# A change to a kernel

A Trainium2 kernel in raw Bass. Each change is traced through the code before it is run; then its result is given, and at the end why.

## The inputs

From the reference program:

~~~python
D_MODEL = 1024
BATCH = 1
SEQ = 512
DEPTH = 1
N_ATTN_HEADS = 8
HEAD_DIM = 64
ATTN_WIDTH = N_ATTN_HEADS * HEAD_DIM
N_CONV_GROUPS = 8
CONV_GROUP_DIM = 64
CONV_WIDTH = N_CONV_GROUPS * CONV_GROUP_DIM
CONV_KSIZE = 3
D_FF = 2816
Q_BLOCK = 128
N_SUBLAYERS = 3
N_MOD = 3
EPS = 1e-6
FFN_RES_WEIGHT = 0.5
MIX_IN_WIDTH = 3 * CONV_WIDTH + 3 * ATTN_WIDTH + 2 * D_MODEL
CHUNK = 64
PLE_DIM = 256
GMLP_GROUPS = 8
GMLP_GROUP_DIM = 128
GMLP_WIDTH = GMLP_GROUPS * GMLP_GROUP_DIM
GMLP_BLOCK = 128
FOX_HEADS = 16
FOX_HEAD_DIM = 64
FOX_WIDTH = FOX_HEADS * FOX_HEAD_DIM
CONV_WIDTH_2 = 3
N_BRANCH = 2
IN_COLS = 2 * GMLP_WIDTH + 3 * FOX_WIDTH + FOX_HEADS + N_BRANCH * D_MODEL
_drawn_inputs = setup_inputs
def setup_inputs(seed=0):
    out = dict(first_inputs(seed))
    for name, value in second_inputs(seed + 1).items():
        if name != "x":
            out[name + "_2"] = value
    return out
def setup_inputs(seed=0):
    import zlib
    import numpy as np
    out = dict(_drawn_inputs(seed))
    spreads = {}
    factors = {'norm1_g': 8.0,
     'norm2_g': 6.278,
     'b_merge': 8.0,
     'norm3_g': 45.82,
     'norm_mix_g_2': 4.313,
     'gmlp_ln_g_2': 8.0,
     'gmlp_ln_b_2': 8.0,
     'norm_ffn_g_2': 12.215,
     'conv_b_2': 12.459,
     'norm_ple_g_2': 200.0,
     'norm_final_g_2': 22.534,
     'gmlp_b_s_2': 3.014,
     'p_2': 8.0,
     'w_ple_2': 8.0,
     'w_ple_gate_2': 8.0}
    for name, (base, spread) in spreads.items():
        noise = np.random.default_rng([zlib.crc32(name.encode()), seed]).standard_normal(out[name].shape)
        drawn = base * np.exp(spread * noise) if base else spread * noise
        out[name] = __import__('jax').numpy.asarray(drawn.astype(out[name].dtype))
    for name, factor in factors.items():
        out[name] = (out[name] * factor).astype(out[name].dtype)
    return out
~~~

## The kernel

This version passes the check below. Parts that the changes do not touch are left out, as marked.

~~~python
from contextlib import ExitStack
import numpy as np
from concourse import mybir
ACT = mybir.ActivationFunctionType
ALU = mybir.AluOpType
F32 = mybir.dt.float32
F32R = mybir.dt.float32r
BF16 = mybir.dt.bfloat16
P = 128
T = 512
D = 1024
ND = D // P
NFF = 22
HALF = NFF // 2
NB = T // P
EPS = 1e-6
# ... lines 17 to 22 stand in the diff
for _name, _n in (
    ("norm1_g", 8), ("norm2_g", 8), ("norm3_g", 8), ("final_g", 8),
    ("norm_mix_g_2", 8), ("norm_ffn_g_2", 8), ("norm_ple_g_2", 8), ("norm_final_g_2", 8),
    ("gmlp_ln_g_2", 8), ("b_ada", 72), ("b_merge", 16), ("conv_w", 12), ("conv_w_2", 132),
    ("conv_b_2", 44),
# ... lines 28 to 37 left out
class Queue:
# ... lines 39 to 42 left out
    def wait(self, *tokens):
        for sem, value in tokens:
            if self.seen.get(id(sem), 0) < value:
                self.seen[id(sem)] = value
                self.prog.append((None, sem.handle, value))
    def do(self, fn, sig=True):
        if not sig:
            self.prog.append((fn, None, 0))
            return None
        self.prog.append((fn, self.sem.handle, 1))
        return self.sem.bump(1)
    def dma(self, fn, sem):
        self.prog.append((fn, sem.handle, 16))
        return sem.bump(16)
# ... lines 57 to 66 left out
        self.name, self.hi, self.lo = name, hi, lo
        self.tok_h, self.tok_l, self.slot = tok_h, tok_l, slot
class Pair:
    def __init__(self, hi, lo, n):
        self.hi, self.lo = hi, lo
        self.tok_h = [[None, None] for _ in range(n)]
        self.tok_l = [[None, None] for _ in range(n)]
    def set(self, k, th, tl):
        self.tok_h[k] = [th, th]
        self.tok_l[k] = [tl, tl]
# ... lines 77 to 83 left out
HALVES = (slice(0, T // 2), slice(T // 2, T))
def block_kernel(nc, io):
# ... lines 86 to 89 left out
    def semaphore(name):
        return Sem(ctx.enter_context(nc.semaphore(name)))
    at = 0
    hres = sb("hres", [P, ND, T], F32, at); at += 16 * KB
    u_hi = sb("u_hi", [P, ND, T], F32R, at); at += 16 * KB
    u_lo = sb("u_lo", [P, ND, T], F32R, at); at += 16 * KB
    w_raw = [sb(f"w_raw{i}", [P, 1024], F32, at + 4 * KB * i) for i in range(N_RAW)]; at += 4 * KB * N_RAW
# ... lines 97 to 109 left out
    gmul = const("gmul_t", [P, 3 * ND], F32)
# ... lines 111 to 116 left out
    negone = const("negone_t", [P, P], F32)
    negtri_r = const("negtri_r", [P, P], F32R)
    negone_r = const("negone_r", [P, P], F32R)
    ones = const("ones_t", [P, 1], F32)
    one_row = const("one_row", [1, P], F32)
    eps = const("eps_t", [P, 1], F32)
    eps2 = const("eps2_t", [P, 1], F32)
    rt = const("rt_t", [P, NB], F32)
    inv = const("inv_t", [P, NB], F32)
    rt2 = const("rt2_t", [P, NB], F32)
    inv2 = const("inv2_t", [P, NB], F32)
    b_f = const("b_f_t", [16, 1], F32)
# ... lines 129 to 135 left out
    cact = const("cact_t", [P, D], F32)
    arena = (cat + 63) // 64 * 64
    assert base + arena + 86 * KB <= nc.sbuf_usable_end, base + arena + 86 * KB - nc.sbuf_usable_end
    def ar(name, shape, dt, kb):
        return sb(name, shape, dt, arena + int(kb * KB))
    sq = [ar(f"sq{i}", [P, T], F32, 64 + 2 * i) for i in range(2)]
    sq2 = [ar(f"sqb{i}", [P, T], F32, 76 + 2 * i) for i in range(2)]
# ... lines 143 to 154 stand in the diff
    ff_a = [ar(f"ff_a{i}", [P, T], F32, 50 + 2 * i) for i in range(3)]
    ff_c = [ar(f"ff_c{i}", [P, T], F32, 56 + 2 * i) for i in range(3)]
    q_a = ar("q_a", [P, 4, T], F32, 0)
    k_a = ar("k_a", [P, 4, T], F32, 8)
    v_a = ar("v_a", [P, NB, T], F32, 16)
# ... lines 160 to 186 left out
    e_t = ar("e_t", [P, ND, P], F32, 16)
    ws = ar("ws", [P, ND, P], F32, 20)
# ... lines 189 to 198 left out
    ple = ar("ple", [P, ND, T], F32, 44)
    sg_t = [ar(f"sg_t{i}", [P, T], F32, 60 + 2 * i) for i in range(2)]
    out_t = ar("out_t", [P, ND, T], F32, 0)
    bank = [ctx.enter_context(nc.psum_tensor(f"bank{i}", [P, T], F32)) for i in range(8)]
    bank_free = [[] for _ in range(8)]
    ncs = nc.dram_tensor("ncs_scratch", [16, T], F32, kind="Internal").ap()
    ple_d = nc.dram_tensor("ple_scratch", [P, ND, T], F32, kind="Internal").ap()
    e_d = nc.dram_tensor("e_scratch", [P, ND, P], F32, kind="Internal").ap()
    sp = Queue(None)
    pe = Queue(semaphore("s_pe"))
    act = Queue(semaphore("s_act"))
    dve = Queue(semaphore("s_dve"))
    pool = Queue(semaphore("s_pool"))
    def mm(out, lhsT, rhs, start, stop, sig=False):
        return pe.do(lambda e: e.matmul(out, lhsT, rhs, start=start, stop=stop, skip_group_check=True), sig)
    def tr(out, in_, sig=False):
        return pe.do(lambda e: e.transpose(out, in_, ident[:, :]), sig)
    def actv(out, in_, func, **kw):
        return act.do(lambda e: e.activation(out, in_, func, **kw))
    def tt(out, a, b, op, q=dve):
        return q.do(lambda e: e.tensor_tensor(out, a, b, op))
    def stt(out, a, s, b, op0, op1):
        return dve.do(lambda e: e.scalar_tensor_tensor(out, a, s, b, op0, op1))
    def ts(out, a, s1, s2, op0, op1=None):
        if op1 is None:
            return dve.do(lambda e: e.tensor_scalar(out, a, s1, s2, op0=op0))
        return dve.do(lambda e: e.tensor_scalar(out, a, s1, s2, op0=op0, op1=op1))
    def recip(out, a):
        return dve.do(lambda e: e.reciprocal(out, a))
    def fill(q, ap, value):
        return q.do(lambda e: e.memset(ap, value))
    def copy(out, a):
        return dve.do(lambda e: e.tensor_copy(out, a))
    def table(i):
        act.do(lambda e: e.add_instruction(mybir.InstLoadActFuncSet(
            name=nc.get_next_instruction_name(), engine=mybir.EngineType.Activation, ins=[], outs=[],
            act_func_set_id=i)), sig=False)
    def f32(ap):
        return ap.bitcast(F32)
# ... lines 238 to 252 stand in the diff
    mod_tok = {}
    def weight(name, src, n=1024):
        stream.append(("w", name, src, n))
    def ada(col):
        stream.append(("a", col, io["w_ada"][col], D))
    def load_next():
        i = st["load"]
# ... lines 260 to 293 stand in the diff
                return
            prep_next()
    def take(name):
        if st["take"] >= len(ready):
            pump()
        t = ready[st["take"]]
        st["take"] += 1
        assert t.name == name, (t.name, name)
        return t
    def release(tile, tok):
        split_free[tile.slot] = [tok]
    class Banks:
        def __init__(self, ids):
            self.ids, self.i = ids, 0
        def next(self):
            b = self.ids[self.i % len(self.ids)]
            self.i += 1
            return b
    def open_bank(b):
        pe.wait(*bank_free[b])
        bank_free[b] = None
    def one(b, piece, part, rhs, half, start, stop):
        kc, tile, col = piece
        c = FULL if half is None else HALVES[half]
        w = (tile.lo if part == 1 else tile.hi)[:, col:col + P]
        x = (rhs.lo if part == 2 else rhs.hi)[:, kc, c]
        toks = (rhs.tok_l if part == 2 else rhs.tok_h)[kc]
        pe.wait(tile.tok_l if part == 1 else tile.tok_h)
        pe.wait(*(toks if half is None else toks[half:half + 1]))
        return mm(bank[b][:, c], w, x, start, stop, sig=stop)
    def single(b, pieces, rhs, half=None, tail=0):
        open_bank(b)
        cut = len(pieces) - tail
        order = [(p, part) for part in (0, 1, 2) for p in pieces[:cut]]
# ... lines 328 to 330 left out
    class Outer:
        def __init__(self, outs, rhs):
            self.outs, self.rhs = outs, rhs
            for b, _ in outs:
                open_bank(b)
        def chunk(self, k, half=None):
            toks = []
            for b, pieces in self.outs:
                for part in (0, 2, 1):
                    start = k == 0 and part == 0 and half != 1
                    stop = k == len(pieces) - 1 and part == 1
                    t = one(b, pieces[k], part, self.rhs, half, start, stop)
                toks.append(t)
            self.toks = toks
# ... lines 345 to 349 left out
    def chunks(tile, n=ND, col=0):
        return [(k, tile, col + P * k) for k in range(n)]
# ... lines 352 to 360 left out
    def natural(names, lhs, banks, evac):
        bs = [banks.next() for _ in range(NB)]
        for b in bs:
            open_bank(b)
        toks = [None] * NB
        for j, name in enumerate(names):
            tile = take(name)
            for x in range(2):
                k = 2 * j + x
                for i, b in enumerate(bs):
                    for part in (0, 2, 1):
# ... lines 372 to 376 left out
                        t = mm(bank[b][:, :], a, w, k == 0 and part == 0, k == 2 * len(names) - 1 and part == 1,
                               sig=end)
                        if end:
                            toks[i] = t
# ... lines 381 to 383 left out
        for i, (b, tok) in enumerate(zip(bs, toks)):
            evac(i, b, tok)
    def drain(gen):
        for _ in gen:
            pass
    def weave(main, steps, per, skip=0):
        due = float(skip)
        alive = True
        for s in [[]] + steps:
            for f in s:
                f()
            while alive and due >= 1:
                due -= 1
                try:
                    next(main)
                except StopIteration:
                    alive = False
            due += per
        drain(main)
    h_tok = [[None, None] for _ in range(ND)]
    ssq_last = [[None, None], [None, None]]
# ... lines 405 to 411 stand in the diff
        for x in range(2 if fold else 1):
            kw = {"scale": vec("final_g", d)} if x else {}
            if d == 0:
                act.wait(*ssq_free[x])
                t = actv(ssq[x][:, c], hres[:, d, c], ACT.Square, **kw)
                ssq_last[x] = [t, t]
                continue
            s = d % 2
            dst = (sq, sq2)[x][s][:, c]
            for h in hs:
# ... lines 422 to 429 stand in the diff
            else:
                for h in hs:
                    last_sq[x][h] = t
    def sums(half, fold=False):
        out = bank[6 + half]
        open_bank(6 + half)
        pe.wait(set_tok)
        first = True
        groups = [[(ssq[0], ones, 0)], [(sq[1], ones, 0)]]
        if fold:
            groups[0] += [(ssq[1], ones, 2), (ssq[0], eps, 2)]
            groups[1] += [(sq2[1], ones, 2), (sq[1], eps, 2)]
        for late, group in enumerate(groups):
            for x in range(2 if fold else 1):
                pe.wait((last_sq if late else ssq_last)[x][half])
            for i in range(2):
                c = 256 * half + P * i
                for tile, w, col in group:
                    end = late == 1 and i == 1 and (tile, w, col) == group[-1]
                    t = mm(out[:, 256 + col + i:257 + col + i], tile[:, c:c + P], w[:, :], first, bool(late), sig=end)
                    first = False
        for x in range(2 if fold else 1):
            sq_free[x][1][half] = [t]
            ssq_free[x] = [t]
        return t
    def inverse(half, tok, fold=False):
        b = 6 + half
        c = slice(2 * half, 2 * half + 2)
        act.wait(tok)
        t2 = None
        if fold:
            t = actv(rt2[:, c], bank[b][:, 258:260], ACT.Sqrt, scale=1.0 / D, bias=eps2[:, :])
            dve.wait(t)
            t2 = recip(inv2[:, c], rt2[:, c])
        t = actv(rt[:, c], bank[b][:, 256:258], ACT.Sqrt, scale=1.0 / D, bias=eps[:, :])
        dve.wait(t)
        t = recip(inv[:, c], rt[:, c])
        return t2 if fold else t, t
    def spread(half, col, toks, start):
        b = 6 + half
        pe.wait(id_tok, *toks)
        for i in range(2):
            w = col[:, 2 * half + i:2 * half + i + 1].to_broadcast([P, P])
            t = mm(bank[b][:, P * i:P * (i + 1)], w, ident[:, :], start and i == 0, True, sig=i == 1)
        return t
    class Normed:
# ... lines 476 to 486 left out
        def high(self, d):
            c, s = HALVES[self.half], d % 4
            dve.wait(self.inv_tok, h_tok[d][self.half], *u0_free[s])
            x = u0[s][:, :]
            self.tx = stt(x, hres[:, d, c], self.gain(d), bank[6 + self.half][:, 0:256], ALU.mult, ALU.mult)
            act.wait(self.tx, *self.free)
            dst = self.u.hi[:, d, c]
# ... lines 494 to 500 left out
        def low(self, d):
            c, s = HALVES[self.half], d % 4
            x, hi = u0[s][:, :], f32(self.u.hi[:, d, c])
            dve.wait(self.u.tok_h[d][self.half], *self.free)
# ... lines 505 to 512 left out
    def last_halves(last, rhs, banks, evac, fold=False):
        table(SQRT)
        for d, pieces, _ in last:
# ... lines 516 to 541 left out
    def boundary(last, rhs, banks, evac, gain, shift, names, fold=False):
# ... lines 543 to 546 left out
        for d, b, tok in ends:
            evac(d, b, tok, 1)
        tiles = [take(x) for x in names]
        bs = [banks.next() for _ in tiles]
# ... lines 551 to 567 left out
        for t, tok in zip(tiles, p.toks):
# ... lines 569 to 575 left out
    def swiglu(m, bg, tg, bu, tu, s):
        act.wait(tg, *s_free[s])
        t1 = actv(ff_s[s][:, :], bank[bg][:, :], ACT.Silu)
        bank_free[bg] = [t1]
        dve.wait(t1, tu, *a_free[s])
        t2 = tt(ff_a[s][:, :], ff_s[s][:, :], bank[bu][:, :], ALU.mult)
        bank_free[bu] = [t2]
        s_free[s] = [t2]
        return t2
    def conv_into(dst, b, tok, m):
# ... lines 586 to 588 left out
        for k in (1, 0):
            n = 2 - k
            dve.wait(t)
            t = stt(dst[:, n:T], bank[b][:, 0:T - n], w[k], dst[:, n:T], ALU.mult, ALU.add)
        bank_free[b] = [t]
        return t
    def convglu(m, bg, tg, bu, tu, s):
        act.wait(*s_free[s])
        t1 = conv_into(ff_s[s][:, :], bg, tg, m)
        act.wait(*c_free[s])
        t2 = conv_into(ff_c[s][:, :], bu, tu, NFF + m)
# ... lines 600 to 602 left out
        t2 = tt(ff_a[s][:, :], ff_s[s][:, :], ff_c[s][:, :], ALU.mult)
        s_free[s] = c_free[s] = [t2]
        return t2
    def ffn_tiles(tag, w_gu, w_dn, first=0, between=lambda: None):
        for h in range(2):
            for m in range(HALF * h, HALF * (h + 1)):
                if m >= first:
                    weight(f"{tag}g{m}", io[w_gu][m])
                    weight(f"{tag}u{m}", io[w_gu][NFF + m])
                between()
            for d in range(ND):
# ... lines 614 to 620 stand in the diff
                m = HALF * h + i
                b2, t2 = list(bs[2 * m:2 * m + 2]), list(toks[2 * m:2 * m + 2])
                for x in "gu"[len(b2):]:
                    t = take(f"{tag}{x}{m}")
                    b = banks.next()
                    tok = finish(single(b, chunks(t), u))
                    release(t, tok)
                    b2.append(b)
                    t2.append(tok)
                s = m % 3
                t = glue(m, b2[0], t2[0], b2[1], t2[1], s)
                th, tl = split_to(act_hi[:, i, :], act_lo[:, i, :], ff_a[s][:, :], t, act_free[0])
# ... lines 633 to 639 stand in the diff
                pieces = [(k, ta, P * k) for k in range(6)] + [(6 + k, tb, P * k) for k in range(5)]
                if h == 1 and d == ND - 1:
                    return [(d, pieces, (ta, tb))], a
                b = banks.next()
                tok = finish(single(b, pieces, a, tail=1 if d == 0 else 0))
                release(ta, tok)
                release(tb, tok)
                evac(h, d, b, tok)
                if h == 0 or d < ND - 2:
                    pump()
            act_free[0] = (tok,)
    def last_dense(names, rhs, banks, evac):
        tiles = [take(x) for x in names[:3]]
        bs = [banks.next() for _ in tiles]
        p = Outer([(b, chunks(t)) for b, t in zip(bs, tiles)], rhs)
        for k in range(ND):
            p.chunk(k)
        for i, (b, t, tok) in enumerate(zip(bs, tiles, p.toks)):
            release(t, tok)
            evac(i, b, tok)
        pump()
        drain(dense([(i, names[i]) for i in range(3, 6)], rhs, banks, evac))
        tiles = [take(x) for x in names[6:]]
        return [(6 + i, chunks(t), (t,)) for i, t in enumerate(tiles)]
    def residual(d, b, tok, half, col=None):
        c = FULL if half is None else HALVES[half]
        dve.wait(tok, *(h_tok[d] if half is None else h_tok[d][half:half + 1]))
        if col is None:
            t = tt(hres[:, d, c], bank[b][:, c], hres[:, d, c], ALU.add)
        else:
            t = stt(hres[:, d, c], bank[b][:, c], col, hres[:, d, c], ALU.mult, ALU.add)
        bank_free[b] = [t]
        for h in ((0, 1) if half is None else (half,)):
            h_tok[d][h] = t
    def mod_col(s, n, d):
        return (3 * s + n) * ND + d
    first_cols = [mod_col(0, n, d) for d in range(ND) for n in (0, 1)]
    ada_left = [mod_col(s, n, d) for s, n in ((0, 2), (1, 0), (1, 1), (1, 2), (2, 0), (2, 1), (2, 2))
                for d in range(ND)]
    def some_ada():
        if ada_left:
            ada(ada_left.pop(0))
    weight("pt", io["pt"])
# ... lines 683 to 698 stand in the diff
    for k in range(4):
        weight(f"mv{k}", io["w_mix_v"][k])
    for c in range(4):
        for j in (8 + c, 4 + c, c):
            weight(f"m{j}", io["w_mix"][j])
            some_ada()
    for j in range(24, 32):
        weight(f"m{j}", io["w_mix"][j])
        some_ada()
    for j in range(4):
        weight(f"co{j}", io["w_co"][j])
    for j in range(4):
        weight(f"ao{j}", io["w_ao"][j])
    for j in range(32, 40):
        weight(f"m{j}", io["w_mix"][j])
    for j in range(ND):
        weight(f"wo{j}", io["w_o1"][j])
    assert not ada_left
    ffn_tiles("2", "w_gu_2", "w_dn_2")
    for j in range(16, 20):
        weight(f"n{j}", io["w_in"][j])
    for x in range(2):
        for k in range(4):
            weight(f"nz{x}{k}", io["w_in_z"][x, k])
# ... lines 723 to 733 left out
    for j in range(8):
        weight(f"ng{j}", io["w_in_g"][j])
    for j in range(8):
        weight(f"ba{j}", io["w_ba"][j])
    for j in range(8):
        weight(f"bb{j}", io["w_bb"][j])
    for j in range(8, 16):
        weight(f"ng{j}", io["w_in_g"][j])
    for j in range(8):
        weight(f"xo{j}", io["w_o2"][j])
    ffn_tiles("3", "w_gu_3", "w_dn_3")
    for j in range(8):
        weight(f"pg{j}", io["w_pg"][j])
    in_sems = []
    def load(q, dst, src, *waits):
        q.wait(*waits)
        s = semaphore(f"s_in{len(in_sems)}")
        in_sems.append(s)
        return q.dma(lambda e: e.dma_start(dst, src), s)
    c_tok = load(act, cact[:, :], io["c"].to_broadcast([P, D]))
    vec_tok = load(act, vecs[:, :], io["vecs"])
    id_tok = load(act, ident[:, :], io["ident"])
    load_next()
    load_next()
    for i in range(4):
# ... lines 759 to 779 stand in the diff
    pool.wait(t)
    mask_tok = pool.do(lambda e: e.affine_select(mask_b[:, :], mask_b[:, :], [[-1, P]], ALU.is_ge, 1e30,
                                                 base=0, channel_multiplier=1))
    t = fill(pool, mask1_b[:, :], 0.0)
    pool.wait(t)
    mask1_tok = pool.do(lambda e: e.affine_select(mask1_b[:, :], mask1_b[:, :], [[1, P]], ALU.is_gt, -1e30,
                                                  base=0, channel_multiplier=-1))
    act.wait(set_tok, c_tok)
    c_tok = actv(cact[:, :], cact[:, :], ACT.Silu)
    dve.wait(vec_tok, c_tok)
    act.wait(vec_tok)
# ... lines 791 to 799 stand in the diff
    ple_tok = []
    def embed(d):
        b = banks.next()
        w = wt[d // 4]
        tok = finish(single(b, chunks(w, 2, 256 * (d % 4)), pt))
        if d % 4 == 3:
# ... lines 806 to 857 stand in the diff
        dve.wait(mod_tok[c])
        return stt(dst, mod[:, c:c + 1], 1.0, vec(f"norm{s + 1}_g", d), ALU.add, ALU.mult)
    def gains(s):
        for d in range(ND):
            t = gain_of(s, d)
        dve.wait(t)
        return lambda d: gmul[:, ND * s + d:ND * s + d + 1]
    def shifts(s):
        def one(d):
            c = mod_col(s, 0, d)
            act.wait(mod_tok[c])
            dve.wait(mod_tok[c])
            return mod[:, c:c + 1]
        return one
# ... lines 872 to 910 stand in the diff
        for t, tok in zip(tiles, p.toks):
            release(t, tok)
        toks += p.toks
    def gate_half(s, x):
        c = mod_col(s, 2, 0)
        for d in range(ND):
            dve.wait(mod_tok[c + d])
        t = ts(gres[:, ND * x:ND * (x + 1)], mod[:, c:c + ND], 0.5, None, ALU.mult)
        dve.wait(t)
    def ff_evac(s, x, fold=False):
        def evac(h, d, b, tok, half=None):
            if h == 0 and d == 0:
                gate_half(s, x)
            residual(d, b, tok, half, gres[:, ND * x + d:ND * x + d + 1])
# ... lines 925 to 934 stand in the diff
        act.wait(tok)
        q_tok[i] = actv(q_a[:, i, :], bank[b][:, :], ACT.Copy, scale=0.125)
        bank_free[b] = [q_tok[i]]
    def evac_k(i, b, tok):
        act.wait(tok)
        k_tok[i] = actv(k_a[:, i, :], bank[b][:, :], ACT.Copy)
        bank_free[b] = [k_tok[i]]
    for i in range(4):
        evac_q(i, bs[i], toks[i])
    drain(dense([(j - 16, f"m{j}") for j in range(16, 20)], u, banks, evac_k))
    def evac_rows(dst, toks):
        def evac(i, b, tok):
            src = bank[b][:, :].rearrange("p (g c) -> p g c", c=P)
            if i % 2 == 0:
                act.wait(tok)
                t = actv(dst(i), src, ACT.Copy)
            else:
                dve.wait(tok)
                t = copy(dst(i), src)
            toks[i] = t
            bank_free[b] = [t]
        return evac
# ... lines 957 to 962 left out
    def evac_conv(i, b, tok):
# ... lines 964 to 978 left out
        else:
# ... lines 980 to 982 left out
            th, tl = split_to(yc_hi[:, c, :], yc_lo[:, c, :], cv_y[:, :], t)
# ... lines 984 to 989 left out
        bank_free[b] = [g_tok[i]]
    banks = Banks([0, 1, 2, 3])
    A0, A1, A2, AO = 4, 5, 6, 7
    COL = {0: (A0, 0, 0), 1: (A1, 0, 512), 3: (A1, 384, 896), 2: (A2, 0, 1024)}
# ... lines 994 to 996 left out
    def scores1(h):
# ... lines 998 to 1027 left out
        for o, w, toks in ((512, 512, (z[1], z[3])), (1024, 512, (z[2], z["s"])), (0, 512, (z[0],))):
            dve.wait(*toks)
            act.wait(*toks, *hd["p_free"])
            th = actv(sp_hi[:, o:o + w], x[:, o:o + w], ACT.Copy)
            dve.wait(th, *hd["p_free"])
            tl = tt(sp_lo[:, o:o + w], x[:, o:o + w], f32(sp_hi[:, o:o + w]), ALU.subtract)
            hd["sp"][o] = (th, tl)
        hd["s3"] = z[3]
    def sticks(h):
        x = sb_t[h % 2]
        pe.wait(cst_tok, mask1_tok, set_tok)
        def minus(b, to, w, o, m):
            for part in (0, 1):
                pe.wait(hd["sp"][o // 512 * 512][part])
# ... lines 1042 to 1048 left out
        for j in (1, 3, 2):
            b, col, _ = COL[j]
# ... lines 1051 to 1056 left out
        toks = {}
# ... lines 1058 to 1064 left out
    def mix1(h):
# ... lines 1066 to 1075 left out
        if r:
            th, tl = split_to(oa_hi[:, c, :], oa_lo[:, c, :], bank[AO][:, :], t)
# ... lines 1078 to 1088 left out
    banks = Banks([0, 1, 2, 3, 4, 5, 6, 7])
# ... lines 1090 to 1106 left out
        bank_free[b] = [m_tok[d]]
# ... lines 1108 to 1111 left out
        bank_free[b] = [y_tok[d]]
    def merging(gate, bias, y, m, merged):
        def evac(d, b, tok):
# ... lines 1115 to 1122 left out
            th, tl = split_to(merged.hi[:, d, :], merged.lo[:, d, :], gate[s][:, :], t)
# ... lines 1124 to 1135 left out
    banks = Banks([0, 1, 2, 3, 4, 5])
    for d in range(ND):
        dve.wait(mod_tok[mod_col(1, 2, d)])
    def evac_wo(d, b, tok, half=None):
        residual(d, b, tok, half, mod[:, mod_col(1, 2, d):mod_col(1, 2, d) + 1])
        stat(d, half)
    last = last_dense([f"wo{j}" for j in range(ND)], merged, banks, evac_wo)
    u, bs, toks = boundary(last, merged, banks, evac_wo, gains(2), shifts(2), ["2g0", "2u0", "2g1", "2u1"])
    evac, evac_h = ff_evac(2, 1, fold=True)
    last, a = ffn("2", u, bs, toks, banks, swiglu, evac)
# ... lines 1146 to 1148 left out
    u, bs, toks = boundary(last, a, banks, evac_h, lambda d: gfold[:, d:d + 1], None,
# ... lines 1150 to 1162 left out
    def evac_qb(x):
        def evac(i, b, tok):
# ... lines 1165 to 1168 left out
    def evac_kb(x):
        def evac(i, b, tok):
# ... lines 1171 to 1177 left out
    def evac_zv(x):
        def evac(i, b, tok):
# ... lines 1180 to 1213 left out
    act.wait(t, bf_tok)
    t = actv(f_x[:, :], bank[b][0:16, :], ACT.Identity, bias=b_f[:, :])
    bank_free[b] = [t]
# ... lines 1217 to 1229 left out
    sp.wait(t)
    s_ncs = semaphore("s_ncs")
    ncs_tok = sp.dma(lambda e: e.dma_start(ncs, f_c[:, :]), s_ncs)
# ... lines 1233 to 1237 left out
    banks = Banks([0, 1, 2, 3])
    S_B, T_B, O_B = (4, 5), 6, 7
    c_sem = [semaphore(f"s_cum{i}") for i in range(2)]
# ... lines 1241 to 1243 left out
    def load_cum(h):
        s = h % 2
        sp.wait(ncs_tok, *fx["c_free"][s])
        cum_tok[h] = sp.dma(lambda e: e.dma_start(at_c[s][:, :], ncs[h:h + 1, :].to_broadcast([P, T])), c_sem[s])
    def fox_scores(x, n):
# ... lines 1249 to 1263 left out
        src, cum = bank[b][:, 0:w], at_c[h % 2][:, 0:w]
        t = dve.do(lambda e: e.tensor_tensor_reduce(pt, src, cum, 1.0, 3e38, ALU.add, ALU.min, mcol))
        bank_free[b] = [t]
# ... lines 1267 to 1270 left out
    def fox_turn(x, n):
# ... lines 1272 to 1277 left out
        dst = at_pt[x][i][:, :, :]
        src = bank[T_B][:, 0:P * (i + 1)].rearrange("p (j c) -> p j c", c=P)
# ... lines 1280 to 1282 left out
        bank_free[T_B] = [t]
        fx["t", x, n] = t
    def fox_mix(x, n):
# ... lines 1286 to 1291 left out
        for j in range(i + 1):
            pe.wait(vb_tok[x][j])
            t = mm(o, at_pt[x][i][:, j, :], v_b[x][:, j, 64 * hh:64 * hh + 64], first and j == 0, j == i,
                   sig=j == i)
        fx["t_free"][i] = [t]
        if n % 8 == 7:
# ... lines 1298 to 1301 left out
            dst = at_o[:, :, :].rearrange("p i (h c) -> p (i h) c", c=64)
            src = bank[O_B][:, :].rearrange("p (g c) -> p g c", c=64)
            fx["o", x, c] = tt(dst, src, rinv[:, :].unsqueeze(2).to_broadcast([P, 8, 64]), ALU.mult)
            bank_free[O_B] = [fx["o", x, c]]
    def fox_out(x, c):
# ... lines 1307 to 1311 left out
        th, tl = split_to(ob_hi[x][:, c, :], ob_lo[x][:, c, :], bank[T_B][:, :], t)
        ob[x].set(c, th, tl)
        bank_free[T_B] = [tl]
    def fox_steps(x):
        out = []
        for n in range(32 + 5):
            s = []
            if 2 <= n < 34:
                s.append(lambda n=n: fox_turn(x, n - 2))
            if n < 32:
                s.append(lambda n=n: fox_scores(x, n))
            if 4 <= n < 36:
                s.append(lambda n=n: fox_mix(x, n - 4))
            if n >= 12 and (n - 12) % 8 == 0:
                s.append(lambda n=n: fox_out(x, (n - 12) // 8))
            out.append(s)
        return out
    table(LOG_EXP)
# ... lines 1330 to 1336 left out
    zu_tok = [None] * ND
    def evac_zu(i, b, tok):
        act.wait(tok)
        zu_tok[i] = actv(zu[:, i, :], bank[b][:, :], ACT.Copy)
        bank_free[b] = [zu_tok[i]]
# ... lines 1342 to 1348 stand in the diff
    for g in range(ND):
        act.wait(zu_tok[g])
        zu_tok[g] = actv(zu[:, g, :], zu[:, g, :], ACT.Gelu_apprx_tanh)
    ga = Pair(ga_hi, ga_lo, ND)
    gate_tok = [None] * ND
    tmp_free = [[], [], []]
    def evac_gate2(i, b, tok):
        act.wait(tok, *(gating_end if i >= 4 else ()))
        gate_tok[i] = actv(m2[i // 4][:, i % 4, :], bank[b][:, :], ACT.Sigmoid)
        bank_free[b] = [gate_tok[i]]
    banks8 = Banks([4, 5, 6, 7])
    gating_end = []
    def gating(g):
        b = banks8.next()
        open_bank(b)
        for i in range(NB):
            pe.wait(xh_tok[i], ws_tok)
            t = mm(bank[b][:, P * i:P * (i + 1)], zv[:, g, i, :], ws[:, g, :], i == 0, True, sig=i == NB - 1)
        s = g % 3
        dst = tmp2[s][:, :].rearrange("p (i c) -> p i c", c=P)
        src = bank[b][:, :].rearrange("p (i c) -> p i c", c=P)
        ex = e_t[:, g, :].unsqueeze(1).to_broadcast([P, NB, P])
        dve.wait(t, e_tok, *tmp_free[s])
        t2 = stt(dst, src, vec("gmlp_ln_g_2", g), ex, ALU.mult, ALU.add)
        bank_free[b] = [t2]
# ... lines 1374 to 1376 left out
        th, tl = split_to(ga_hi[:, g, :], ga_lo[:, g, :], tmp2[s][:, :], t2, [t])
# ... lines 1378 to 1381 left out
    banks = Banks([0, 1, 2, 3, 4, 5])
# ... lines 1383 to 1387 left out
        bank_free[b] = [m_tok[d]]
# ... lines 1389 to 1395 left out
        bank_free[b] = [y_tok[d]]
# ... lines 1397 to 1401 left out
    def evac_xo(d, b, tok, half=None):
        residual(d, b, tok, half)
        stat(d, half)
    last = last_dense([f"xo{j}" for j in range(8)], merged, banks, evac_xo)
    u, bs, toks = boundary(last, merged, banks, evac_xo, lambda d: vec("norm_ffn_g_2", d), None,
                           ["3g0", "3u0", "3g1", "3u1"])
    def evac_ff3(h, d, b, tok, half=None):
# ... lines 1409 to 1411 left out
    last, a = ffn("3", u, bs, toks, banks, convglu, evac_ff3)
    ple_tok = load(sp, ple[:, :, :], ple_d, ple_st, *a.tok_h[HALF - 1], *a.tok_l[HALF - 1])
    u, bs, toks = boundary(last, a, banks, lambda d, b, tok, half: evac_ff3(1, d, b, tok, half),
                           lambda d: vec("norm_ple_g_2", d), None, ["pg0", "pg1", "pg2", "pg3"])
    sg_free = [[], []]
    def evac_pg(d, b, tok, half=None):
        s = d % 2
        c = FULL if half is None else HALVES[half]
        hs = (0, 1) if half is None else (half,)
# ... lines 1421 to 1423 left out
        bank_free[b] = [t]
        dve.wait(t, ple_tok)
        t = tt(x, x, ple[:, d, c], ALU.mult)
        dve.wait(t, *[h_tok[d][h] for h in hs])
        t = tt(hres[:, d, c], hres[:, d, c], x, ALU.add)
        sg_free[s] = [t]
        for h in hs:
            h_tok[d][h] = t
        stat(d, half)
    for i in range(4):
        evac_pg(i, bs[i], toks[i])
    drain(dense([(j, f"pg{j}") for j in range(4, 6)], u, banks, evac_pg))
    tiles = [take("pg6"), take("pg7")]
    last = [(6 + i, chunks(t), (t,)) for i, t in enumerate(tiles)]
    it, ends = last_halves(last, u, banks, evac_pg)
    o_tok = []
    def store(half, it):
        c = HALVES[half]
        dve.wait(it)
        for d in range(ND):
            dve.wait(h_tok[d][half])
            t = stt(out_t[:, d, c], hres[:, d, c], vec("norm_final_g_2", d), bank[6 + half][:, 0:256],
                    ALU.mult, ALU.mult)
            if d % 2:
                o_tok.append(load(sp, io["out"][:, d - 1:d + 1, c], out_t[:, d - 1:d + 1, c], t))
    for d, b, tok in ends:
        evac_pg(d, b, tok, 1)
    t = sums(1)
    it2, _ = inverse(1, t)
# ... lines 1453 to 1459 stand in the diff
            sp.run(e)
        @block.tensor
        def _(e):
            pe.run(e)
        @block.vector
        def _(e):
            dve.run(e)
        @block.scalar
        def _(e):
            act.run(e)
        @block.gpsimd
        def _(e):
            pool.run(e)
def _layout(i):
    def tiles(w):
# ... lines 1475 to 1497 left out
        "w_gu_1": tiles(i["ffn1_w_gu"][0]),
# ... lines 1499 to 1525 left out
    io = {k: nc.dram_tensor(f"in_{k}_dram", s, F32, kind="ExternalInput").ap() for k, s in shapes.items()}
# ... lines 1527 to 1536 left out
~~~

## The check

Each version is built for the chip and then run in the instruction-level simulator with its race detector on. The run must end, and the outputs must be finite and agree with the reference within bounds. A version can fail by a data race, a semaphore race, a deadlock, NaN or inf, wrong values, a read of memory that it has not written, or a refusal by the build. The simulator fills memory that was never written with NaN and refuses most reads of bytes that still belong to an earlier tile.

## Change 1, to the kernel above

~~~diff
--- before.py
+++ after.py
@@ -17,6 +17,7 @@
 KB = 1024
 SQRT, LOG_EXP = 3, 6
 N_RAW = 4
+N_MORE = 4
 N_SPLIT = 6
 VEC = {}
 NVEC = 0
@@ -143,12 +144,14 @@
     ssq = [ar("ssq0", [P, T], F32, 68), ar("ssq1", [P, T], F32, 74)]
     u0 = [ar(f"u0_{i}", [P, T // 2], F32, 70 + i) for i in range(4)]
     u0_full = [ar(f"u0f_{i}", [P, T], F32, 70 + 2 * i) for i in range(2)]
-    xn = ar("xn", [P, ND, T], F32, 0)
-    ws_s = ar("ws_s", [P, ND, P], F32, 16)
-    lnb = ar("lnb", [P, D], F32, 20)
-    bs_row = ar("bs_row", [1, D], F32, 24)
-    e_s = ar("e_s", [P, ND, P], F32, 28)
-    negtri = ar("negtri_s", [P, P], F32, 32)
+    sq4 = sq + sq2
+    inv_s = ar("inv_s", [P, T], F32, 74)
+    ws_s = ar("ws_s", [P, ND, P], F32, 80)
+    lnb = ar("lnb", [P, D], F32, 56)
+    bs_row = ar("bs_row", [1, D], F32, 60)
+    e_s = ar("e_s", [P, ND, P], F32, 64)
+    negtri = ar("negtri_s", [P, P], F32, 84)
+    raw_more = [ar(f"raw_m{i}", [P, 1024], F32, 4 * i) for i in range(N_MORE)]
     act_hi = ar("act_hi", [P, HALF, T], F32R, 0)
     act_lo = ar("act_lo", [P, HALF, T], F32R, 22)
     ff_s = [ar(f"ff_s{i}", [P, T], F32, 44 + 2 * i) for i in range(3)]
@@ -238,15 +241,20 @@
     def vec(name, i):
         c = VEC[name] + i
         return vecs[:, c:c + 1]
-    def split_to(hi, lo, src, tok, free=()):
+    def split_to(hi, lo, src, tok, free=(), q=dve):
         act.wait(tok, *free)
         th = actv(hi, src, ACT.Copy)
-        dve.wait(tok, th)
-        tl = tt(lo, src, f32(hi), ALU.subtract)
+        q.wait(tok, th)
+        tl = tt(lo, src, f32(hi), ALU.subtract, q)
         return th, tl
     stream = []
-    raw_sem = [semaphore(f"s_raw{i}") for i in range(N_RAW)]
+    raw_sem = [semaphore(f"s_raw{i}") for i in range(N_RAW + N_MORE)]
     raw_free = [[] for _ in range(N_RAW)]
+    def raw_slot(i):
+        if i < N_MORE:
+            return raw_more[i], (raw_sem[N_RAW + i], 16), []
+        i -= N_MORE
+        return w_raw[i % N_RAW], (raw_sem[i % N_RAW], 16 * (i // N_RAW + 1)), raw_free[i % N_RAW]
     split_free = [[] for _ in range(N_SPLIT)]
     st = {"load": 0, "prep": 0, "split": 0, "take": 0, "hold": 0}
     ready = []
@@ -260,34 +268,34 @@
         if i >= len(stream):
             return
         _, _, src, n = stream[i]
-        s = i % N_RAW
-        sp.wait(*raw_free[s])
-        dst = w_raw[s][:, 0:n]
-        sp.dma(lambda e: e.dma_start(dst, src), raw_sem[s])
+        raw, tok, free = raw_slot(i)
+        sp.wait(*free)
+        dst = raw[:, 0:n]
+        sp.dma(lambda e: e.dma_start(dst, src), tok[0])
         st["load"] += 1
-    def prep_next():
+    def prep_next(q=dve):
         i = st["prep"]
         kind, name, _, n = stream[i]
-        s = i % N_RAW
-        tok = (raw_sem[s], 16 * (i // N_RAW + 1))
-        raw = w_raw[s][:, 0:n]
+        raw, tok, free = raw_slot(i)
+        raw = raw[:, 0:n]
         if kind == "a":
             dve.wait(tok)
             c = VEC["b_ada"] + name
             bias, dst = vecs[:, c:c + 1], mod[:, name:name + 1]
             t = dve.do(lambda e: e.tensor_tensor_reduce(raw, raw, cact[:, :], 1.0, bias, ALU.mult, ALU.add, dst))
             mod_tok[name] = t
-            raw_free[s] = [t]
+            free[:] = [t]
         else:
             k = st["split"] % N_SPLIT
             st["split"] += 1
             hi, lo = w_hi[k][:, 0:n], w_lo[k][:, 0:n]
-            th, tl = split_to(hi, lo, raw, tok, split_free[k])
+            th, tl = split_to(hi, lo, raw, tok, split_free[k], q)
             split_free[k] = None
-            raw_free[s] = [tl]
+            free[:] = [tl]
             ready.append(Tile(name, hi, lo, th, tl, k))
         st["prep"] += 1
-        load_next()
+        if st["load"] < st["prep"] + N_RAW:
+            load_next()
     def pump():
         while st["prep"] < len(stream) and st["prep"] != st["hold"]:
             if stream[st["prep"]][0] == "w" and split_free[st["split"] % N_SPLIT] is None:
@@ -405,7 +413,7 @@
     last_sq = [[None, None], [None, None]]
     sq_free = [[[[], []], [[], []]], [[[], []], [[], []]]]
     ssq_free = [[], []]
-    def stat(d, half=None, fold=False, adder=pool):
+    def stat(d, half=None, fold=False):
         hs = (0, 1) if half is None else (half,)
         c = FULL if half is None else HALVES[half]
         act.wait(*[h_tok[d][h] for h in hs])
@@ -422,8 +430,8 @@
                 act.wait(*sq_free[x][s][h])
             t = actv(dst, hres[:, d, c], ACT.Square, **kw)
             if d < ND - 1:
-                adder.wait(t, *[ssq_last[x][h] for h in hs])
-                t = tt(ssq[x][:, c], ssq[x][:, c], dst, ALU.add, q=adder)
+                pool.wait(t, *[ssq_last[x][h] for h in hs])
+                t = tt(ssq[x][:, c], ssq[x][:, c], dst, ALU.add, q=pool)
                 for h in hs:
                     ssq_last[x][h] = t
                     sq_free[x][s][h] = [t]
@@ -614,7 +622,7 @@
                 weight(f"{tag}d{h}{d}a", io[w_dn][d, h, :, 0:768], 768)
                 weight(f"{tag}d{h}{d}b", io[w_dn][d, h, :, 768:1408], 640)
                 between()
-    def ffn(tag, u, bs, toks, banks, glue, evac):
+    def ffn(tag, u, bs, toks, banks, glue, evac, also=lambda: None):
         for h in range(2):
             a = Pair(act_hi, act_lo, HALF)
             for i in range(HALF):
@@ -633,7 +641,9 @@
                 a.set(i, th, tl)
                 a_free[s] = [th, tl]
                 pump()
-            if h == 1:
+            if h == 0:
+                also()
+            else:
                 u_free[:] = [[t2[1]], [t2[1]]]
             for d in range(ND):
                 ta, tb = take(f"{tag}d{h}{d}a"), take(f"{tag}d{h}{d}b")
@@ -683,16 +693,12 @@
     weight("ple0", io["w_ple"][0])
     weight("ple1", io["w_ple"][1])
     st["hold"] = len(stream)
-    ada(first_cols[0])
-    ada(first_cols[1])
-    for x in ("g0", "u0", "g1", None, "u1", "g2", "u2"):
-        if x:
-            weight("1" + x, io["w_gu_1"][(NFF if x[0] == "u" else 0) + int(x[1])])
-        else:
-            ada(first_cols[2])
-            ada(first_cols[3])
-    for c in first_cols[4:]:
+    first_outs = ("g0", "u0", "g1", "u1", "g2", "u2")
+    for i, c in enumerate(first_cols):
         ada(c)
+        if i in (1, 3, 5):
+            for x in first_outs[i - 1:i + 1]:
+                weight("1" + x, io["w_gu_1"][(NFF if x[0] == "u" else 0) + int(x[1])])
     ffn_tiles("1", "w_gu_1", "w_dn_1", first=3, between=some_ada)
     for j in range(12, 20):
         weight(f"m{j}", io["w_mix"][j])
@@ -759,21 +765,13 @@
         t = load(sp, hres[:, 2 * i:2 * i + 2, :], io["xt"][:, 2 * i:2 * i + 2, :])
         h_tok[2 * i] = [t, t]
         h_tok[2 * i + 1] = [t, t]
-    load_next()
-    ws_tok = load(sp, ws_s[:, :, :], io["ws"])
-    lnb_tok = load(sp, lnb[:, :], io["ln_b"].to_broadcast([P, D]))
-    bs_tok = load(sp, bs_row[:, :], io["b_s"])
-    load_next()
-    ntri_tok = load(sp, negtri[:, :], io["negtri"])
-    bf_tok = load(sp, b_f[:, :], io["b_f"])
+    for i in range(2, N_RAW + N_MORE):
+        load_next()
     fill(dve, ones[:, :], 1.0)
     fill(dve, one_row[:, :], 1.0)
     fill(dve, negone[:, :], -1.0)
     fill(dve, eps2[:, :], EPS * EPS)
     set_tok = fill(dve, eps[:, :], EPS)
-    pool.wait(ntri_tok, set_tok)
-    for o, i in ((negtri_r, negtri), (negone_r, negone)):
-        pool.do(lambda e, o=o, i=i: e.tensor_copy(o[:, :], i[:, :]))
     pool.wait(id_tok)
     cst_tok = pool.do(lambda e: e.tensor_copy(ident_b[:, :], ident[:, :]))
     t = fill(pool, mask_b[:, :], 0.0)
@@ -791,9 +789,6 @@
     banks = Banks([0, 1, 2, 3, 4, 5])
     tp = take("pt")
     wt = [take("ple0"), take("ple1")]
-    for d in range(ND):
-        for h in (None,) if d < ND - 1 else (0, 1):
-            stat(d, h, adder=dve)
     pt = Pair(tp.hi.rearrange("p (k t) -> p k t", t=T), tp.lo.rearrange("p (k t) -> p k t", t=T), 2)
     for k in range(2):
         pt.set(k, tp.tok_h, tp.tok_l)
@@ -806,52 +801,33 @@
             release(w, tok)
         if d == ND - 1:
             release(tp, tok)
-        q = dve if d % 2 else act
-        q.wait(tok)
-        t = copy(ple[:, d, :], bank[b][:, :]) if d % 2 else actv(ple[:, d, :], bank[b][:, :], ACT.Copy)
+        act.wait(tok)
+        t = actv(ple[:, d, :], bank[b][:, :], ACT.Copy)
         bank_free[b] = [t]
         ple_tok.append(t)
-    def constant(x):
-        b = banks.next()
-        open_bank(b)
-        pe.wait(ws_tok, lnb_tok, bs_tok, set_tok)
-        for i in range(4):
-            g = 4 * x + i
-            o = bank[b][:, P * i:P * (i + 1)]
-            mm(o, lnb[:, P * g:P * (g + 1)], ws_s[:, g, :], i == 0, False)
-            t = mm(o, one_row[:, :], bs_row[:, P * g:P * (g + 1)], False, True, sig=i == 3)
-        act.wait(t)
-        t = actv(e_s[:, 4 * x:4 * x + 4, :], bank[b][:, :].rearrange("p (g c) -> p g c", c=P), ACT.Copy)
-        bank_free[b] = [t]
-        return t
-    for d in range(4):
-        embed(d)
-    its = []
-    for h in range(2):
-        t, _ = inverse(h, sums(h))
-        its.append(t)
-    its = [spread(h, inv, [its[h]], False) for h in range(2)]
-    xn_tok = []
-    dve.wait(*its)
+    open_bank(6)
+    pe.wait(set_tok)
+    sq4_free = [[] for _ in sq4]
     for d in range(ND):
-        for h in range(2):
-            c = HALVES[h]
-            dve.wait(h_tok[d][h])
-            t = tt(xn[:, d, c], hres[:, d, c], bank[6 + h][:, 0:256], ALU.mult)
-            bank_free[6 + h] = [t]
-        xn_tok.append(t)
-    dve.wait(ws_tok)
-    ws_tok = fill(dve, ws_s[64:128, :, 0:64], 0.0)
+        x = sq4[d % 4]
+        act.wait(*h_tok[d], *sq4_free[d % 4])
+        t = actv(x[:, :], hres[:, d, :], ACT.Square)
+        pe.wait(t)
+        t = mm(bank[6][:, :], negone[:, :], x[:, :], d == 0, d == ND - 1, sig=True)
+        sq4_free[d % 4] = [t]
+        if d % 2:
+            embed(d // 2)
+    act.wait(t)
+    table(SQRT)
+    t = actv(inv_s[:, :], bank[6][:, :], ACT.Sqrt, scale=-1.0 / D, bias=eps[:, :])
+    bank_free[6] = [t]
+    dve.wait(t)
+    inv_tok = recip(inv_s[:, :], inv_s[:, :])
     for d in range(4, 8):
         embed(d)
-    constant(0)
-    e_tok = constant(1)
     pool.wait(*ple_tok)
     s_ple = semaphore("s_ple")
     ple_st = pool.dma(lambda e: e.dma_start(ple_d, ple[:, :, :]), s_ple)
-    pool.wait(e_tok)
-    s_e = semaphore("s_e")
-    e_st = pool.dma(lambda e: e.dma_start(e_d, e_s[:, :, :]), s_e)
     def gain_of(s, d):
         dst = gmul[:, ND * s + d:ND * s + d + 1]
         c = mod_col(s, 1, d)
@@ -872,39 +848,39 @@
     u = Pair(u_hi, u_lo, ND)
     uf = [[], []]
     bs, groups = [], []
-    def first_chunk(d):
-        while mod_col(0, 1, d) not in mod_tok:
-            prep_next()
+    def first_high(d):
         tg = gain_of(0, d)
         x = u0_full[d % 2][:, :]
-        act.wait(tg, xn_tok[d], *uf[d % 2])
-        tx = actv(x, xn[:, d, :], ACT.Identity, scale=gmul[:, d:d + 1], bias=shifts(0)(d))
+        dve.wait(tg, inv_tok, *h_tok[d], *uf[d % 2])
+        tx = stt(x, hres[:, d, :], gmul[:, d:d + 1], inv_s[:, :], ALU.mult, ALU.mult)
         act.wait(tx)
-        th = actv(u_hi[:, d, :], x, ACT.Copy)
-        return tx, th
-    def group(names):
-        for _ in names:
-            prep_next()
-        tiles = [take("1" + x) for x in names]
-        b = [banks.next() for _ in tiles]
-        bs.extend(b)
-        groups.append((Outer([(i, chunks(t)) for i, t in zip(b, tiles)], u), tiles))
-    ahead = first_chunk(0)
-    group(("g0", "u0", "g1"))
+        return tx, actv(u_hi[:, d, :], x, ACT.Identity, bias=shifts(0)(d))
+    def first_low(d, tx, th):
+        dve.wait(tx, th)
+        tl = stt(u_lo[:, d, :], u0_full[d % 2][:, :], shifts(0)(d), f32(u_hi[:, d, :]), ALU.add, ALU.subtract)
+        u.set(d, th, tl)
+        uf[d % 2] = [tl]
     for d in range(ND + 2):
         if d < ND:
-            tx, th = ahead
-            if d < ND - 1:
-                ahead = first_chunk(d + 1)
-            dve.wait(tx, th)
-            tl = tt(u_lo[:, d, :], u0_full[d % 2][:, :], f32(u_hi[:, d, :]), ALU.subtract)
-            u.set(d, th, tl)
-            uf[d % 2] = [tl]
-            groups[0][0].chunk(d)
-        if d == 0:
-            group(("u1", "g2", "u2"))
-        if d >= 2:
-            groups[1][0].chunk(d - 2)
+            prep_next()
+            if d:
+                first_low(d - 1, *ahead)
+            prep_next()
+            ahead = first_high(d)
+        elif d == ND:
+            first_low(ND - 1, *ahead)
+        if d < 3:
+            names = first_outs[2 * d:2 * d + 2]
+            for _ in names:
+                prep_next(pool)
+            tiles = [take("1" + x) for x in names]
+            b = [banks.next() for _ in tiles]
+            bs.extend(b)
+            groups.append((Outer([(i, chunks(t)) for i, t in zip(b, tiles)], u), tiles))
+        for g, (p, tiles) in enumerate(groups):
+            if 0 <= d - 1 - g < ND:
+                p.chunk(d - 1 - g)
+    groups[2][0].chunk(ND - 1)
     st["hold"] = -1
     toks = []
     for p, tiles in groups:
@@ -925,10 +901,41 @@
             if h == 1:
                 stat(d, half, fold)
         return evac, lambda d, b, tok, half: evac(1, d, b, tok, half)
-    act.wait(ple_st, e_st)
-    dve.wait(ple_st, e_st)
+    ws_tok = load(sp, ws_s[:, :, :], io["ws"])
+    lnb_tok = load(sp, lnb[:, :], io["ln_b"].to_broadcast([P, D]), ple_st)
+    bs_tok = load(sp, bs_row[:, :], io["b_s"], ple_st)
+    ntri_tok = load(sp, negtri[:, :], io["negtri"])
+    bf_tok = load(sp, b_f[:, :], io["b_f"])
+    pool.wait(ntri_tok, set_tok)
+    for o, i in ((negtri_r, negtri), (negone_r, negone)):
+        pool.do(lambda e, o=o, i=i: e.tensor_copy(o[:, :], i[:, :]))
+    def constant(x):
+        b = 6 + x
+        open_bank(b)
+        pe.wait(ws_tok, lnb_tok, bs_tok, set_tok)
+        for i in range(4):
+            g = 4 * x + i
+            o = bank[b][:, P * i:P * (i + 1)]
+            mm(o, lnb[:, P * g:P * (g + 1)], ws_s[:, g, :], i == 0, False)
+            t = mm(o, one_row[:, :], bs_row[:, P * g:P * (g + 1)], False, True, sig=i == 3)
+        act.wait(t)
+        t = actv(e_s[:, 4 * x:4 * x + 4, :], bank[b][:, :].rearrange("p (g c) -> p g c", c=P), ACT.Copy)
+        bank_free[b] = [t]
+        return t
+    e_st = []
+    def constants():
+        nonlocal ws_tok
+        dve.wait(ws_tok)
+        ws_tok = fill(dve, ws_s[64:128, :, 0:64], 0.0)
+        constant(0)
+        pool.wait(constant(1))
+        s_e = semaphore("s_e")
+        e_st.append(pool.dma(lambda e: e.dma_start(e_d, e_s[:, :, :]), s_e))
+        act.wait(*e_st)
+    act.wait(ple_st)
+    dve.wait(ple_st)
     evac, evac_h = ff_evac(0, 0)
-    last, a = ffn("1", u, bs, toks, banks, swiglu, evac)
+    last, a = ffn("1", u, bs, toks, banks, swiglu, evac, constants)
     u, bs, toks = boundary(last, a, banks, evac_h, gains(1), shifts(1), [f"m{j}" for j in range(12, 16)])
     q_tok, k_tok = [None] * 4, [None] * 4
     def evac_q(i, b, tok):
@@ -1342,7 +1349,7 @@
     weave(dense([(j, f"n{j}") for j in range(7)], u, banks, evac_zu), fox_steps(1), 7 * 24 / 37)
     drain(dense([(7, "n7")], u, banks, evac_zu))
     sp.wait(bank_free[T_B][0])
-    e_tok = load(sp, e_t[:, :, :], e_d, e_st)
+    e_tok = load(sp, e_t[:, :, :], e_d, *e_st)
     ws_tok = load(sp, ws[:, :, :], io["ws"])
     dve.wait(ws_tok)
     ws_tok = fill(dve, ws[64:128, :, 0:64], 0.0)
@@ -1453,7 +1460,7 @@
     it2 = spread(1, inv, [it2], False)
     store(0, it)
     store(1, it2)
-    sp.wait(ncs_tok, ple_st, e_st, *o_tok)
+    sp.wait(ncs_tok, ple_st, *e_st, *o_tok)
     with nc.Block() as block:
         @block.sync
         def _(e):
~~~

### Trace

1. Hunks in order.
- `N_MORE = 4`; tiles `sq4`, `inv_s` (74 KB), `ws_s` (80), `lnb` (56), `bs_row` (60), `e_s` (64), `negtri` (84), `raw_more` (0..16); `xn` goes.
- `split_to` gets `q`; `raw_slot` maps stream items to slots; 8 raw semaphores.
- `load_next`/`prep_next` use `raw_slot`, with a guard on the refill.
- `stat` loses `adder`; `ffn` gets `also`.
- The opening stream is reordered; 8 items are loaded early; constant loads move later.
- The norm-1 statistic becomes matmuls with `negone` into bank 6, then `inv_s`.
- `first_high`/`first_low` replace `first_chunk`, with three groups of two outputs.
- `constants()` runs inside ffn 1 on banks 6 and 7; `e_st` becomes a list.

2. Raw slots. Items 0..3 use `raw_more`, with semaphores 4..7 at 16. Item 4 maps to slot 0, sem 0 at 16; item 8 to slot 0 at 32; item 11 to slot 3 at 32. Eight loads are issued first (2 + 6). Refill needs `st["load"] < st["prep"] + N_RAW`: after item 3, 8 < 8 is false; after item 4, 8 < 9 loads item 8, whose slot was item 4's. `free[:] = [t]` mutates the list in `raw_free`, so `sp.wait(*free)` sees it. Each re-increment of a semaphore thus follows its consumer's wait on the former value. Slot reuse holds.

3. Does anything overwrite `raw_more` too early? The list for i < 4 is thrown away, and `act_hi` (0..22 KB) covers it. Items 0..2 are read by ACT and DVE splits, item 3 by a DVE reduce that also writes in place. The first `act_hi` write follows `act.wait(tok, *free)` with tok from swiglu's DVE multiply, a higher count on the one DVE semaphore than those reads. ACT's own reads are covered because each `tl` waited `th`.

4. Stream order. Items: 0 pt, 1 ple0, 2 ple1, 3 and 4 ada, 5 g0, 6 u0, 7 and 8 ada, 9 g1, 10 u1, 11 and 12 ada, 13 g2, 14 u2, then ten ada to 24. The loop at d=0 preps two ada and two weights; d=1 and 2 the same; d=3..7 two ada each: 16 ada in all. `first_cols` alternates shift and scale, so both mod columns of d exist at `first_high(d)`. Split slots: pt 0, ple0 1, ple1 2, g0 3, u0 4, g1 5, u1 0, g2 1, u2 2. Slots 0..2 are released by embed(3) and embed(7) before the loop, so no `*None` occurs.

5. Split on Pool. `tl = tt(lo, src, f32(hi), ALU.subtract, q)` reads and writes SBUF only; the Trainium skill's rule that GPSIMD cannot touch PSUM is kept. F32R output on Pool already occurs in the `negtri_r` copies. The slot's former PE reader is waited by ACT, and Pool waits `th`, so the order carries. PE waits `tile.tok_l`.

6. Statistic. `open_bank(6)`, then eight matmuls, start at d=0, stop at d=7, 512 fp32 columns: one bank exactly. Embeds between use banks 0..5, so no `start` clears bank 6. `negone` is ordered by `pe.wait(set_tok)`. `sq4[d % 4]` is reused after `sq4_free`, the PE token. `t` after the loop is still the last matmul, since embed's `t` is local. Every partition receives minus the column sum; `scale=-1.0 / D` restores the sign before Sqrt. `dve.wait(t)` precedes the reciprocal.

7. Normalised input. `first_high` waits `tg, inv_tok, h_tok, uf`; ACT waits tx and adds the shift; `first_low` waits th and computes (x + shift) − hi. `u0_full[d % 2]` is rewritten at d after tl of d−2, issued at iteration d−1. Each DVE read-after-write has its token. Shift, gain and inverse are the norm's terms in order.

8. Chunks. d=1: group 0 chunk 0. d=2: chunk 1 and group 1 chunk 0. d=3: chunks 2, 1, 0. d=8: 7, 6, 5 after `first_low(7)`. d=9: groups 1 and 2 take 7 and 6; the trailing line takes group 2 chunk 7. Eight embeds leave the bank counter at 2, so groups get banks 2-3, 4-5, 0-1; ffn's next bank is 2, g0's, freed by the first swiglu. `bs` is g0 u0 g1 u1 g2 u2, as ffn slices it.

9. Moved constants: overlaps. `ple` is 44..60, so `lnb` (56..60) overlaps it; its load waits `ple_st`. `bs_row` 60..64 meets no printed earlier writer. `e_s` overlaps `sq` (64..68): PE reads of `sq4` were waited before Sqrt, and `act.wait(*e_st)` precedes later ACT squares into `sq`. `inv_s` shares 74 KB with `ssq1`, written only under fold, long after. `negtri` ends at 84.5 KB, under 86.

10. Does `sticks` read `negtri_r` unordered? The copies used to precede `cst_tok`; now they follow it, and `pe.wait(cst_tok, mask1_tok, set_tok)` no longer names them. Before that, however, `sums` makes PE wait `ssq_last`, Pool tokens from ffn 1's `stat` additions, issued after the copies. Reaching that count of Pool's one semaphore requires the copies' increments too. Later writers over 84 KB are likewise behind ACT's wait on `sq_free`. The lost wait is replaced.

11. `constants()`. `nonlocal ws_tok` binds block_kernel's variable. The DVE fill waits the load; `constant` waits that fill's token. Bank 6 is free after the Sqrt read, bank 7 is untouched; later `sums` waits the ACT evacuation. Within a bank `start` only at i==0, with disjoint columns, is one of the safe idioms the PSUM page of the Trainium skill lists.

12. Deadlock? ACT waits `e_st`, Pool waits ACT's constant(1) and `ntri_tok`. SP's lnb load waits `ple_st`, which depends only on embeds. SP's item 9 waits Pool's g0 split, which depends on th(0) and the inverse, all earlier in program order. No wait points forward.

13. ACT table: the added `table(SQRT)` precedes Sqrt; the later Silu follows the same state that ffn 2 meets after `last_halves`. Users of 80..86 KB in left-out lines come after these waits but are not visible.

14. No fault was found. The riskiest access is the late `negtri_r`/`negone_r` copy, closed by `pe.wait((last_sq if late else ssq_last)[x][half])`; next is `e_s` over `sq`, closed by `act.wait(*e_st)`. The forecast is a pass.

Verdict before the run: it passes the check (chance of passing: 84 in 100).

### Result

The version passed the check.

## Why change 1 passed

A near version failed with a data race:

~~~text
RaceCondition: Single-core race (core 0)
WRITE(w_raw0_52) without proper synchronization with prior op WRITE(w_raw0_52) that updates s_raw0 to 16, but this WRITE only waited on s_raw0 >= 0. Both are SDMA packets (numbered per (queue, engine) ring, over the whole run, in the order their producers registered them): prior is packets on HWDGE queue of SP (qSPDynamicHW) engines 0,1,2,3,4,5,6,7,8,9,10,11,12,13,14,15 (#8 on engine 0); current is packets on HWDGE queue of SP (qSPDynamicHW) engines 0,1,2,3,4,5,6,7,8,9,10,11,12,13,14,15 (#12 on engine 0): same ring (engine 0), but no packet from #8 up to (not including) #12 carries DMB or WB,  [cut]
[cut]
~~~

From that version to this one:

~~~diff
--- before.py
+++ after.py
@@ -295,5 +295,6 @@
             ready.append(Tile(name, hi, lo, th, tl, k))
         st["prep"] += 1
-        load_next()
+        if st["load"] < st["prep"] + N_RAW:
+            load_next()
     def pump():
         while st["prep"] < len(stream) and st["prep"] != st["hold"]:
~~~

The riskiest place is the refill of the raw weight slots. Eight loads now run ahead, items 0 to 3 in `raw_more` and 4 to 7 in `w_raw`, while `raw_slot` gives item 8 the buffer of item 4, `w_raw[0]`.

`raw_free[0]` is empty until item 4 is prepared, so `sp.wait(*free)` orders nothing before that. The line `if st["load"] < st["prep"] + N_RAW:` holds the refill back: after item 3 it tests 8 < 8, after item 4 it tests 8 < 9, and by then `free[:] = [t]` has filled the list. From item 8 on, item L starts only once item L-4, the last user of its slot, is prepared.

The near version called `load_next()` after every prep. Preparing item 0 therefore sent item 8 into `w_raw0` behind an empty wait. The message shows this: the earlier write takes `s_raw0` to 16, and the new one "only waited on s_raw0 >= 0". The DMA page gives the rule: a shared queue or engine does not order two DMAs; the completion semaphore does.

The kernel before the change was protected by its count. It loaded four items ahead for four slots, so each prep freed exactly the slot that the next load took.

On a chip. No chip run of this version is shown, and a pass in the simulator leaves that open.

The trace in hindsight. The forecast was right. Step 2 decided it: it tested the guard at the two trips that matter, 8 < 8 after item 3 and 8 < 9 after item 4, and saw that `free[:] = [t]` changes the list in `raw_free`. The pass settles, for the simulator, the doubts over the late `negtri_r` copies and over `e_s` lying on `sq`. Step 10 leaned on calls of `sums` whose callers are largely left out, and step 13 on left-out lines for the users of 80 to 86 KB and on an unprinted table set for Silu.

To carry over. When a prefetch is deepened with extra one-time slots, check that the refill still starts only after the previous user of the recycled slot has recorded its release, because a wait on an empty release list orders nothing.
